# A change to a kernel

A Trainium2 kernel in Tile. Each change is traced through the code before it is run; then its result is given, and at the end why.

## The inputs

From the reference program:

~~~python
D_MODEL = 1024
BATCH = 1
SEQ = 512
DEPTH = 2
MIX_WIDTH = D_MODEL // 2
RET_HEAD_DIM = 128
RET_HEADS = MIX_WIDTH // RET_HEAD_DIM
RET_CHUNK = 128
ROPE_BASE = 10000.0
RWKV_HEAD_DIM = 64
RWKV_HEADS = MIX_WIDTH // RWKV_HEAD_DIM
DECAY_LORA = 64
AAA_LORA = 64
GATE_LORA = 128
CONV_WIDTH = 3
N_BRANCHES = 3
RET_COLS = 4 * MIX_WIDTH
RWKV_COLS = 3 * MIX_WIDTH + DECAY_LORA + AAA_LORA + GATE_LORA
CONV_COLS = 3 * MIX_WIDTH
IN_COLS = RET_COLS + RWKV_COLS + CONV_COLS
N_GROUPS = 4
EXPERTS_PER_GROUP = 8
N_EXPERTS = N_GROUPS * EXPERTS_PER_GROUP
EXPERT_FF = D_MODEL // 2
TOP_K = 2
MOE_BLOCK = 128
NORM_EPS = 1e-6
HEAD_NORM_EPS = 1e-5
RWKV_NORM_EPS = 64e-5
kernel_name = 'hybrid_retention_rwkv7_shortconv_hmoe_block'
F32 = jnp.float32
~~~

The reference program's inputs, by name, type and shape:

~~~text
x: float32 [1, 512, 1024]
c: float32 [1, 1024]
positions: int32 [1, 512]
norm1_g: float32 [2, 1024]
norm2_g: float32 [2, 1024]
final_norm_g: float32 [1024]
w_ada: float32 [2, 1024, 6144]
b_ada: float32 [2, 6144]
w_in: float32 [2, 1024, 5376]
w_gate: float32 [2, 1024, 3072]
b_gate: float32 [2, 3072]
ret_gn_g: float32 [2, 512]
rwkv_mu: float32 [2, 1792]
rwkv_w0: float32 [2, 512]
rwkv_w_lora: float32 [2, 64, 512]
rwkv_a0: float32 [2, 512]
rwkv_a_lora: float32 [2, 64, 512]
rwkv_g_lora: float32 [2, 128, 512]
rwkv_k_k: float32 [2, 512]
rwkv_k_a: float32 [2, 512]
rwkv_r_k: float32 [2, 8, 64]
rwkv_gn_g: float32 [2, 512]
conv_w: float32 [2, 3, 512]
w_branch: float32 [2, 3, 512, 1024]
w_o: float32 [2, 1024, 1024]
w_router_group: float32 [2, 1024, 4]
b_router_group: float32 [2, 4]
w_router_expert: float32 [2, 1024, 32]
b_router_expert: float32 [2, 32]
w_exp_gate: float32 [2, 32, 1024, 512]
w_exp_up: float32 [2, 32, 1024, 512]
w_exp_down: float32 [2, 32, 512, 1024]
~~~

## The kernel

This version passes the check below. Parts that the changes do not touch are left out, as marked.

~~~python
import math
from contextlib import ExitStack
import numpy as np
import concourse.bass as bass
import concourse.tile as tile
from concourse import mybir
F32 = mybir.dt.float32
F32R = mybir.dt.float32r
I32 = mybir.dt.int32
AF = mybir.ActivationFunctionType
OP = mybir.AluOpType
AX = mybir.AxisListType
PSUM = bass.MemoryType.PSUM
D = 1024
S = 512
L = 2
NT = S // 128
KB = D // 128
MW = 512
NE = 32
NG = 4
EG = 8
FF = 512
CAP = 64
RWKV0 = 2048
CONV0 = 2048 + 1792
CDEC = math.exp(-0.5)
BIG = 1.0e30
CW = {}
# ... lines 30 to 32 left out
    parts = {}
# ... lines 34 to 69 left out
CONSTS = _consts()
LG = [math.log1p(-(2.0 ** (-5.0 - h))) for h in range(4)]
VROWS = {}
def _vrows():
    o = 0
    for n, r in (("norm1_g", 8), ("norm2_g", 8), ("b_ada", 48), ("b_gate", 24), ("ret_gn_g", 4), ("rwkv_w0", 4),
                 ("rwkv_a0", 4), ("rwkv_k_k", 4), ("rwkv_k_a", 4), ("rwkv_r_k", 4), ("rwkv_gn_g", 4),
                 ("pad", 12), ("rwkv_mu", 14), ("conv_w", 12)):
        VROWS[n] = (o, r)
        o += r
    return o
NV = _vrows()
MERGE = [(d, i) for d in range(8) for i in (0, 2, 1)]
class Arena:
    count = 0
    def __init__(self, nc, base, start, size, bufs=1):
        self.nc, self.base, self.pos, self.end, self.bufs, self.tags = nc, base, start, start + size, bufs, {}
    def tile(self, shape, dt, tag=None, name=None, bufs=None):
        n = int(np.prod(shape[1:]))
        tag = tag or name
        bufs = bufs or self.bufs
        kind = F32R if dt == F32R else F32
        if tag not in self.tags:
            size = (n + 7) // 8 * 8
            slots = []
            for i in range(bufs):
                Arena.count += 1
                slots.append(self.nc.alloc_sbuf_tensor_at("%s_at%d" % (tag, Arena.count), [128, size], kind,
                                                          offset=self.base + 4 * (self.pos + size * i)).ap())
            self.tags[tag] = [slots, size, kind, 0]
            self.pos += size * bufs
            assert self.pos <= self.end, (tag, self.pos, self.end)
        t = self.tags[tag]
        assert n <= t[1] and bufs == len(t[0]) and kind == t[2], (tag, n, t[1], bufs)
        ap = t[0][t[3] % bufs][:shape[0], :n]
        t[3] += 1
        if dt != kind:
            ap = ap.bitcast(dt)
        if len(shape) > 2:
            names = ["d%d" % i for i in range(len(shape) - 1)]
            ap = ap.rearrange("p (%s) -> p %s" % (" ".join(names), " ".join(names)),
                              **{a: b for a, b in zip(names[1:], shape[2:])})
        return ap
    def __enter__(self):
        return self
    def __exit__(self, *a):
        return False
def _kb(a, b):
    return int(a * 256), int((b - a) * 256)
SB_ALL = 207.75
SB_CP = (0, 15.25)
SB_W = (15.25, 47.25)
SB_HT = (47.25, 79.25)
SB_X = (79.25, 95.25)
SB_MG = (95.25, 111.25)
SB_MT = (111.25, 143.25)
SB_YS = (143.25, 191.25)
SB_YIN = (191.25, 199.25)
SB_MISC = (199.25, 206.5)
SB_FILL = (206.5, 207.75)
SB_RING = tuple(47.25 + 8 * i for i in range(4)) + tuple(143.25 + 8 * i for i in range(6))
SB_LAST = (CW["i2"][0] + 7) // 8 * 8 / 256
SB_RING2 = (15.25, 23.25, 31.25, 191.25)
SB_XG = (39.25, 47.25)
SB_EXTRA = (27.25, 31.25)
SB_WX = (15.25, 19.25, 23.25, 31.25, 35.25, 191.25, 195.25)
AHEAD = 7
SB_MIX = (79.25, 207.75)
class Kern:
    def __init__(self, ctx, tc, I, out, dbg=None):
        self.tc, self.nc, self.I, self.out = tc, tc.nc, I, out
        self.dbg = dbg or {}
        e = ctx.enter_context
        self.base = (self.nc._sbuf_addr_for_side("left") + 31) // 32 * 32
        self.dr = e(tc.tile_pool(name="dr", bufs=1, space=bass.MemoryType.DRAM))
        self.ps = e(tc.tile_pool(name="ps", bufs=1, space=PSUM))
        self.cp = self.area(SB_CP)
        self.wp = self.area(SB_W, 4)
        self.early, self.ready, self.todo = {}, {}, []
        self.xres = self.area(SB_X).tile([128, NT, D], F32, name="x")
    def area(self, at, bufs=1):
        return Arena(self.nc, self.base, *_kb(*at), bufs=bufs)
    def c(self, name):
        o, n = CW[name]
        n1 = CW["i2"][0]
        return self.consts[0][:, o:o + n] if o < n1 else self.consts[1][:, o - n1:o - n1 + n]
    def psum(self, tag="sm"):
        return self.ps.tile([128, 512], F32, tag=tag, name="ps_" + tag, bufs={"mm": 2, "sm": 4, "rt": 2}[tag])
    def rsqrt(self, pool, x, n):
        nc = self.nc
        y = pool.tile([128, n], F32, tag="rsq_y%d" % n, name="rsq_y", bufs=2)
        s = pool.tile([128, n], F32, tag="rsq_s%d" % n, name="rsq_s", bufs=2)
        xh = pool.tile([128, n], F32, tag="rsq_x%d" % n, name="rsq_x", bufs=2)
        nc.vector.tensor_scalar(y.bitcast(I32), x.bitcast(I32), -0.5, float(0x5F3759DF), op0=OP.mult, op1=OP.add)
        nc.vector.tensor_scalar(xh, x, -0.5, None, op0=OP.mult)
        for _ in range(3):
            nc.vector.tensor_tensor(s, y, y, op=OP.mult)
            nc.vector.tensor_tensor(s, s, xh, op=OP.mult)
            nc.vector.scalar_tensor_tensor(y, s, 1.5, y, op0=OP.add, op1=OP.mult)
        return y
    def split(self, hi, lo, src, eng=None):
        nc = self.nc
        nc.scalar.activation(hi, src, AF.Copy)
        (eng or nc.vector).tensor_tensor(lo, src, hi.bitcast(F32), op=OP.subtract)
    def setup(self):
        nc, I = self.nc, self.I
        n0, n1 = CW["before"][0], CW["i2"][0]
        self.consts = [self.cp.tile([128, n], F32, name="consts%d" % i) for i, n in enumerate((n1, CONSTS.shape[1] - n1))]
        self.cv = [self.cp.tile([128, NV], F32, name="cv%d" % l) for l in range(L)]
# ... lines 179 to 181 left out
        self.cosT = self.cp.tile([128, S], F32, name="cosT")
        self.sinT = self.cp.tile([128, S], F32, name="sinT")
        self.scol = self.cp.tile([128, 8], F32, name="scol")
        for l in range(L):
            nc.scalar.dma_start(self.cv[l], I["vecs"][l])
        self.mod = [self.cp.tile([128, 48], F32, name="mod%d" % l) for l in range(L)]
        self.mod_a = [self.cp.tile([128, 8], F32, name="mod_a%d" % i) for i in range(2)]
        dram = lambda shape, name: self.dr.tile(shape, F32, name=name)
# ... lines 190 to 194 left out
    def x_src(self, l):
        return self.I["x"].rearrange("b s d -> (b s) d") if l == 0 else self.x_dram
    def col(self, l, name, i=0, n=1):
        o, r = VROWS[name]
        return self.cv[l][:, o + i:o + i + n]
    def rope_tables(self, pool):
        nc, I = self.nc, self.I
        pi = pool.tile([128, S], I32, name="posi")
        nc.sync.dma_start(pi, I["positions"].rearrange("b s -> (b s)")[None, :].to_broadcast([128, S]))
        a = pool.tile([128, S], F32, name="ang")
        nc.vector.tensor_copy(a, pi)
        nc.vector.tensor_scalar(a, a, self.c("invf"), None, op0=OP.mult)
        n = pool.tile([128, S], F32, name="nturn")
# ... lines 208 to 218 left out
        b = pool.tile([128, S], F32, name="angc")
        m = pool.tile([128, S], F32, name="angm")
# ... lines 221 to 225 left out
    def silu_c(self, pool):
        nc, I = self.nc, self.I
        cT = pool.tile([128, 8], F32, name="cT")
        nc.sync.dma_start(cT, I["c"])
        nc.scalar.activation(self.scol, cT, AF.Silu)
    def ada_load(self, pool, l, pieces):
        res = []
        for p in pieces:
            w = pool.tile([128, 2, 8, 128], F32, tag="w_ada", name="w_ada", bufs=8)
            self.nc.sync.dma_start(w, self.I["w_ada"][l, 2 * p:2 * p + 2].rearrange("b p k c -> p b k c"))
            res.append((p, w))
        return res
    def ada(self, pool, l, loaded):
        nc = self.nc
        rows = []
        for p, w in loaded:
# ... lines 242 to 246 left out
            r = pool.tile([128, 256], F32, tag="ada_rows", name="ada_rows", bufs=2)
# ... lines 248 to 254 left out
    def fill(self, n=1):
        nc = self.nc
        for _ in range(min(n, len(self.todo))):
            l, u = self.todo.pop(0)
            w = self.wp.tile([128, 8, 128], F32, tag="raw", name="w_ada")
            nc.sync.dma_start(w, self.I["w_ada"][l, u])
            nc.gpsimd.tensor_tensor(w, w, self.scol[:, :, None].to_broadcast([128, 8, 128]), op=OP.mult)
            acc = self.fp.tile([128, 128], F32, tag="acc", name="acc", bufs=2)
            nc.vector.tensor_reduce(acc, w.rearrange("p k c -> p c k"), axis=AX.X, op=OP.add)
            pc = self.psum("rt")
            nc.tensor.matmul(pc[:, :1], acc, self.c("ones")[:, :1], start=True, stop=True)
            nc.vector.tensor_tensor(self.mod[l][:, u:u + 1], pc[:, :1], self.col(l, "b_ada", u), op=OP.add)
    def mod_cols(self, l, which):
        nc = self.nc
        g = self.col(l, "norm1_g" if which == 0 else "norm2_g", 0, 8)
        sh = self.mod[l][:, 24 * which:24 * which + 8]
        sc = self.mod[l][:, 24 * which + 8:24 * which + 16]
        a = self.mod_a[which]
        nc.vector.scalar_tensor_tensor(a, sc, 1.0, g, op0=OP.add, op1=OP.mult)
        return a, sh
    def inv_rms(self, pool, ss, n):
        self.nc.vector.tensor_scalar(ss, ss, 1.0 / D, 1e-6, op0=OP.mult, op1=OP.add)
        return self.rsqrt(pool, ss, n)
    def wsplit(self, src, kblocks, eng=None, pool=None, bufs=2):
        nc, pool = self.nc, pool or self.wp
        raw = self.wp.tile([128, 8, 128], F32, tag="raw", name="raw")[:, :kblocks]
        nc.sync.dma_start(raw, src)
        hi = pool.tile([128, 8, 128], F32R, tag="whi", name="whi", bufs=bufs)[:, :kblocks]
        lo = pool.tile([128, 8, 128], F32R, tag="wlo", name="wlo", bufs=bufs)[:, :kblocks]
        self.split(hi, lo, raw, eng)
        return hi, lo
    def mm3(self, ps, w, x, kblocks):
        n, last = 0, 3 * kblocks - 1
        for k in range(kblocks):
            for a, b in ((0, 0), (0, 1), (1, 0)):
                self.nc.tensor.matmul(ps, w[a][:, k], x[b][:, k], start=n == 0, stop=n == last)
                n += 1
    def proj(self, l, name, col0, nblk, eng=None):
        for i in range(nblk):
            at = col0 + i * 128
            ps = self.ready.pop((name, l, at), None)
            if ps is None:
                w = self.early.pop((name, l, at), None) or self.wsplit(self.I[name][l, at // 128], 8, eng)
                ps = self.psum("mm")
                self.mm3(ps, w, self.hT, 8)
            yield ps
    def norm1(self, l):
# ... lines 302 to 305 left out
        hT = self.hT = (ht.tile([128, 8, S], F32R, name="hTh"), ht.tile([128, 8, S], F32R, name="hTl"))
        first = [RWKV0 + o for o in (3 * MW, 3 * MW + 128, MW, MW + 128)]
        w_in = lambda at: self.I["w_in"][l, at // 128]
        if l == 0:
# ... lines 310 to 317 left out
            ss = np_.tile([128, NT], F32, name="ss")
            for t in range(NT):
                junk = np_.tile([128, D], F32, tag="junk", name="junk")
# ... lines 321 to 330 left out
        R = np_.tile([128, S], F32, name="R")
        nc.scalar.activation(R, pr, AF.Copy)
        a, b = self.mod_a[0], self.mod[l][:, :8]
        def turned(k):
            pt = self.psum()
            for t in range(NT):
                nc.tensor.transpose(pt[:, t * 128:(t + 1) * 128], x[:, t, k * 128:(k + 1) * 128], c("ident"))
            return pt
        def parts(k, h):
            nc.scalar.activation(hT[0][:, k], h, AF.Identity, bias=b[:, k:k + 1])
            if k % 2:
                nc.scalar.activation(h, h, AF.Identity, bias=b[:, k:k + 1])
                nc.gpsimd.tensor_tensor(hT[1][:, k], h, hT[0][:, k].bitcast(F32), op=OP.subtract)
            else:
                nc.vector.scalar_tensor_tensor(hT[1][:, k], h, b[:, k:k + 1], hT[0][:, k].bitcast(F32),
                                               op0=OP.add, op1=OP.subtract)
        if l:
            self.mod_cols(l, 0)
            for k in range(8):
                h = np_.tile([128, S], F32, tag="h", name="h", bufs=4)
# ... lines 351 to 353 left out
        xr = np_.tile([128, 8, S], F32, name="xr")
# ... lines 355 to 357 left out
        for u in range(5):
# ... lines 359 to 365 left out
            for k in (2 * u, 2 * u + 1) if u < 4 else ():
                nc.vector.scalar_tensor_tensor(a[:, k:k + 1], self.mod[0][:, 8 + k:9 + k], 1.0, self.col(0, "norm1_g", k),
                                               op0=OP.add, op1=OP.mult)
                h = np_.tile([128, S], F32, tag="h", name="h", bufs=2)
# ... lines 370 to 374 left out
    def ss_rows(self, pool, ssx):
        ss = pool.tile([128, NT], F32, name="ss")
        self.nc.vector.tensor_tensor(ss, ssx[:, 0], ssx[:, 1], op=OP.add)
        return ss
    def dense(self, l):
# ... lines 380 to 382 left out
        def area(n, at=None, bufs=1):
            nonlocal o
            a = o if at is None else at
            o = max(o, a + n)
            return self.area((a, a + n), bufs)
# ... lines 388 to 404 left out
        self.hb = self.fp.tile([128, 24], F32, name="hb")
# ... lines 406 to 414 left out
    def put(self, i, b, y):
        self.nc.sync.dma_start(self.yd[i][b * 128:(b + 1) * 128], y)
    def ret(self, l, pool, between):
        nc, c = self.nc, self.c
        b2 = lambda tag: pool.tile([128, S], F32, tag=tag, name=tag)
        def blk(o, h):
            ps = next(self.proj(l, "w_in", o * MW + h * 128, 1, nc.gpsimd))
            self.fill()
            return ps
        A, B, C, Dt, E, F, G, H = "rA rB rC rD rE rF rG rH".split()
        for h in range(4):
# ... lines 426 to 492 left out
            gn = pool.tile([128, 1], F32, tag="gn", name="gn", bufs=2)
# ... lines 494 to 496 left out
    def head_norm(self, pool, out, cen, sq, ps, n, w, eps):
        nc = self.nc
        m = pool.tile([128, n], F32, tag="hn_m%d" % n, name="hn_m", bufs=2)
        nc.vector.tensor_reduce(m, ps, axis=AX.X, op=OP.add)
        nc.vector.tensor_scalar(m, m, 1.0 / w, None, op0=OP.mult)
        nc.vector.tensor_tensor(cen, ps, m[:, :, None].to_broadcast([128, n, w]), op=OP.subtract)
        nc.scalar.activation(sq, cen, AF.Square)
        v = pool.tile([128, n], F32, tag="hn_v%d" % n, name="hn_v", bufs=2)
        nc.vector.tensor_reduce(v, sq, axis=AX.X, op=OP.add)
        nc.vector.tensor_scalar(v, v, 1.0 / w, eps, op0=OP.mult, op1=OP.add)
        r = self.rsqrt(pool, v, n)
        nc.vector.tensor_tensor(out, cen, r[:, :, None].to_broadcast([128, n, w]), op=OP.mult)
    def conv(self, l, pool):
        nc = self.nc
        def blk(o, b):
            ps = next(self.proj(l, "w_in", CONV0 + o * MW + b * 128, 1, nc.gpsimd))
            self.fill()
            return ps
        for b in range(4):
            u, o = [pool.tile([128, S], F32, tag=t, name=t) for t in ("cA", "cB")]
# ... lines 517 to 530 left out
    def shifted(self, l, ps, blk, o):
        nc = self.nc
        mu = self.col(l, "rwkv_mu", blk)
        nc.scalar.activation(o, ps, AF.Copy, scale=self.omu[:, blk:blk + 1])
        nc.vector.scalar_tensor_tensor(o[:, 1:], ps[:, :S - 1], mu, o[:, 1:], op0=OP.mult, op1=OP.add)
        return o
    def rwkv(self, l, rw):
        nc, c, I = self.nc, self.c, self.I
        sm, b2p = rw["sm"], rw["b2"]
        b2 = lambda tag, bufs=1: b2p.tile([128, S], F32, tag=tag, name=tag, bufs=bufs)
        self.omu = sm.tile([128, 14], F32, name="omu")
        nc.vector.tensor_scalar(self.omu, self.col(l, "rwkv_mu", 0, 14), -1.0, 1.0, op0=OP.mult, op1=OP.add)
        half = sm.tile([128, 16], F32, name="halfc")
# ... lines 544 to 556 left out
        self.tts = rw["tts"].tile([128, 16, 64], F32, name="tts")
# ... lines 558 to 561 left out
    def rwkv_half(self, l, hf, rw, b2, half, wal, gl, wa, gd):
        nc, c, I = self.nc, self.c, self.I
        tts, sm = self.tts, rw["sm"]
        Lt = rw["lt"].tile([128, 4, 8, 64], F32, name="Lt")
        X = rw["x"].tile([128, 4, 8, 128], F32, name="X")
        WV = rw["wv"].tile([128, 4, 8, 128], F32, name="WV")
# ... lines 568 to 576 left out
        for b in range(2):
# ... lines 578 to 581 left out
            sg = ek.tile([128, 8, 65], F32, tag="e0", name="sg")
# ... lines 583 to 585 left out
            Lc = ek.tile([128, 8, 65], F32, tag="e1", name="Lc")
            nc.vector.tensor_tensor_scan(Lc.rearrange("p c t -> p (c t)"), c("scan"), sg.rearrange("p c t -> p (c t)"),
                                         0.0, op0=OP.mult, op1=OP.add)
            dd = sm.tile([128, 8], F32, tag="dd", name="dd", bufs=2)
            nc.vector.tensor_tensor(dd, Lc[:, :, 64], Lc[:, :, 32], op=OP.subtract)
            nc.vector.tensor_tensor(dd[:, :7], dd[:, :7], Lc[:, 1:, 32], op=OP.add)
            Dm = ek.tile([128, 8, 65], F32, tag="e2", name="Dm")
            nc.vector.tensor_tensor(Dm, Lc, Lc[:, :, 32:33].to_broadcast([128, 8, 65]), op=OP.subtract)
            E = ek.tile([128, 8, 65], F32, tag="e3", name="E")
# ... lines 595 to 611 left out
            rn = sm.tile([128, 8], F32, tag="rn", name="rn", bufs=2)
# ... lines 613 to 622 left out
            KR = rw["kr"].tile([128, 3, S], F32, tag="KR", name="KR", bufs=2)
            KRs.append(KR)
            Kb = ek.tile([128, 4, 2, 2, 64], F32, tag="Kb", name="Kb")
# ... lines 626 to 635 left out
            rk = sm.tile([128, 128], F32, tag="rk", name="rk", bufs=1)
# ... lines 637 to 686 left out
        P = pt_.tile([64, 32, 32], F32, tag="P", name="P")
        T = pt_.tile([64, 32, 32], F32, tag="T", name="T")
        tmp = pt_.tile([64, 32 * 32], F32, tag="tmp", name="tmp")
# ... lines 690 to 698 left out
        TT = pt_.tile([64, 32, 32], F32, tag="P", name="TT")
# ... lines 700 to 702 left out
        TA = b2("Ei").rearrange("p (n s) -> p n s", s=32)
# ... lines 704 to 733 left out
        GQ = rw["gq"].tile([128, 2, 8, 128], F32, name="GQ")
# ... lines 735 to 747 left out
        H = hsp.tile([128, 2, 8, 64], F32, name="H")
# ... lines 749 to 755 left out
        SS = hsp.tile([128, 8, 2, 64], F32, name="SS")
# ... lines 757 to 764 left out
        YN = hsp.tile([128, 2, 4, 2, 64], F32, name="YN")
# ... lines 766 to 789 left out
    def gate(self, l, mg, d, i, eng=None):
        ps, = self.proj(l, "w_gate", i * D + d * 128, 1, eng)
        self.fill()
        tg = mg.tile([128, S], F32, tag="b2", name="b2")
        self.nc.scalar.activation(tg, ps, AF.Tanh, scale=0.5, bias=self.hb[:, i * 8 + d:i * 8 + d + 1])
        return tg
    def merge(self, l, mg, gates):
        nc, I, c = self.nc, self.I, self.c
        mt, ys, yi = self.area(SB_MT), self.area(SB_YS), self.area(SB_YIN)
        ms_ = self.misc = self.area(SB_MISC)
        b2 = lambda: mg.tile([128, S], F32, tag="b2", name="b2")
# ... lines 801 to 804 left out
        wrt = ms_.tile([128, 8, NG + NE], F32, name="wrt")
        nc.scalar.dma_start(wrt, I["w_router"][l])
        brt = ms_.tile([1, NG + NE], F32, name="brt")
        nc.scalar.dma_start(brt, I["b_router"][l][None, :])
        yS = []
        for i in (0, 2, 1):
            hi = ys.tile([128, 4, S], F32R, name="yh%d" % i)
            lo = ys.tile([128, 4, S], F32R, name="yl%d" % i)
            y = yi.tile([128, 4, S], F32, name="yin")
# ... lines 814 to 818 left out
        mT = (mt.tile([128, 8, S], F32R, name="mTh"), mt.tile([128, 8, S], F32R, name="mTl"))
# ... lines 820 to 838 left out
        cb = ms_.tile([128, NG + NE], F32, name="cb")
# ... lines 840 to 843 left out
        def spread(out, col, scale=1.0):
            n = out.shape[1]
            dg = op_.tile([128, 256], F32, tag="dg", name="dg", bufs=2)[:, :n].rearrange("p (k e) -> p k e", e=128)
            nc.vector.tensor_tensor(dg, c("ident")[:, None, :].to_broadcast([128, n // 128, 128]),
                                    self.mod[l][:, col:col + n // 128][:, :, None].to_broadcast([128, n // 128, 128]),
                                    op=OP.mult)
            pg = self.psum()[:, :n]
            nc.tensor.matmul(pg, c("ones"), dg.rearrange("p k e -> p (k e)"), start=True, stop=True)
            nc.scalar.activation(out, pg, AF.Copy, scale=scale)
        g2b = ms_.tile([128, D], F32, name="g2b")
        ss = ms_.tile([128, 4, NT], F32, name="ss")
        raw = ms_.tile([128, NT, NG + NE], F32, name="rawlg")
        nc.vector.memset(raw, 0.0)
        def turn(q, t):
            pt = self.psum()[:, :256]
            for j in range(2):
                nc.tensor.transpose(pt[:, j * 128:(j + 1) * 128], x[:, t, q * 256 + j * 128:q * 256 + (j + 1) * 128], c("ident"))
            xT = op_.tile([128, 256], F32, tag="xT", name="xT", bufs=2)
            nc.scalar.activation(xT, pt, AF.Copy)
            return q, t, xT
        def logits(q, t, xT):
            pl = self.psum()[:, :NG + NE]
            for j in range(2):
                nc.tensor.matmul(pl, xT[:, j * 128:(j + 1) * 128], wrt[:, 2 * q + j], start=j == 0, stop=j == 1)
            nc.vector.tensor_tensor(raw[:, t], raw[:, t], pl, op=OP.add)
        new, turned = [], []
        def behind(n):
            while len(turned) > n:
                logits(*turned.pop(0))
            while len(new) > n:
                turned.append(turn(*new.pop(0)))
        for q in range(4):
            hi, lo = (places[q % 2].tile([128, 8, 256], F32R, tag=n, name=n) for n in ("oh", "ol"))
            for j in range(2):
                w = self.wp.tile([128, 8, 128], F32, tag="raw", name="raw")
# ... lines 879 to 881 left out
            g1b = op_.tile([128, 256], F32, tag="g1b", name="g1b", bufs=2)
            spread(g1b, 16 + 2 * q, 0.5)
            spread(g2b[:, q * 256:(q + 1) * 256], 40 + 2 * q)
            for t in range(NT):
# ... lines 886 to 894 left out
                u = op_.tile([128, 256], F32, tag="u", name="u", bufs=2)
# ... lines 896 to 906 left out
        self.rawlg, self.cb, self.g2b = raw, cb, g2b
        if "xm" in self.dbg:
            nc.sync.dma_start(self.dbg["xm"].rearrange("(t p) d -> p t d", p=128), x)
    def moe(self, l):
        nc, I, c = self.nc, self.I, self.c
        ms_, x, r = self.misc, self.xres, self.r2
        a, b = self.mod_a[1], self.mod[l][:, 24:32]
        mt = self.area(SB_MT)
        xh = mt.tile([128, NT, D], F32R, name="xh")
        xl = mt.tile([128, NT, D], F32R, name="xl")
        rp = self.area((SB_MG[0] + 9, SB_MG[1]))
        lg = ms_.tile([128, NT, NG + NE], F32, name="lg")
        for t in range(NT):
            nc.vector.scalar_tensor_tensor(lg[:, t], self.rawlg[:, t], r[:, t:t + 1], self.cb, op0=OP.mult, op1=OP.add)
        pos, late = self.route(self.area(SB_FILL), rp, lg)
        xs, cut = self.area(SB_XG, 2), D - 256
        for t in range(NT):
            xr = xs.tile([128, D], F32, tag="xr", name="xr")
            nc.scalar.activation(xr, x[:, t], AF.Copy, scale=r[:, t:t + 1])
            nc.scalar.activation(xh[:, t], x[:, t], AF.Copy, scale=r[:, t:t + 1])
            nc.gpsimd.tensor_tensor(xl[:, t, :cut], xr[:, :cut], xh[:, t, :cut].bitcast(F32), op=OP.subtract)
        mp = self.mp = self.area(SB_MG)
        self.xgp = self.area(SB_XG)
        self.loaded, self.l = {}, l
        self.ring = [self.area((o, o + 8)) for o in SB_RING + SB_RING2 + ((SB_LAST,) if l == L - 1 else ())]
        self.env = (l, x, a, b, self.g2b, xh, xl)
        self.order = []
        for e in range(0, NE, 2):
            self.order += [(e + j, i) for j in range(2) for i in range(4)]
            self.order += [(e + j, i) for i in (4, 5) for j in range(2)]
        self.nload = self.slot = 0
        half = len(self.order) // 2
        self.narrow = range(half - 8, half + AHEAD)
        up = lambda e: lambda k: self.weight(e, k // 2)[:, k % 2]
        for g in range(8):
            oh = mp.tile([128, NT, 4, CAP], F32R, tag="oh", name="oh")
            for t in range(NT):
                nc.vector.tensor_tensor(oh[:, t], c("iota64")[:, None, :].to_broadcast([128, 4, CAP]),
                                        pos[:, t, 4 * g:4 * g + 4][:, :, None].to_broadcast([128, 4, CAP]), op=OP.is_equal)
            if g == 0:
                for t in range(NT):
                    nc.vector.scalar_tensor_tensor(xl[:, t, cut:], x[:, t, cut:], r[:, t:t + 1],
                                                   xh[:, t, cut:].bitcast(F32), op0=OP.mult, op1=OP.subtract)
            xg = self.gather(oh.rearrange("p t e s -> p t (e s)"), 4 * CAP)
            for q in range(2):
                hT = []
                es = [4 * g + 2 * q + j for j in range(2)]
                for j in range(2):
                    o = (2 * q + j) * CAP
                    hT.append(self.expert_up(lambda k, o=o: xg(k)[:, o:o + CAP], up(es[j])))
                    if not es[j]:
                        wt, nxt, cum = late()
                ohp = oh[:, :, 2 * q:2 * q + 2].rearrange("p t e s -> p t (e s)")
                wcol = [[wt[:, t, es[j]:es[j] + 1] for t in range(NT)] for j in range(2)]
                if g == 3 and q == 1:
                    plans = self.extra_plan(pos, wt, nxt, cum)
                self.expert_down(hT, lambda j, f, es=es: self.weight(es[j], 4 + f // 2)[:, f % 2], ohp, wcol,
                                 last=g == 7 and q == 1)
            if g == 3:
                while self.nload < self.narrow[-1] + 1:
                    self.fetch()
                self.extra(*plans)
        if "x" in self.dbg:
            nc.sync.dma_start(self.dbg["x"].rearrange("(t p) d -> p t d", p=128), x)
        if l == L - 1:
            self.final(x)
        else:
            for t in range(NT):
                nc.scalar.dma_start(self.x_dram[t * 128:(t + 1) * 128], x[:, t])
    def fetch(self):
        nc, I, l = self.nc, self.I, self.l
        n = len(SB_RING) if self.nload in self.narrow else len(self.ring)
        ring = self.ring[self.slot % n]
        self.slot = (self.slot % n + 1) % n
        e, part = self.order[self.nload]
        self.nload += 1
        t = ring.tile([128, 2048], F32, tag="w", name="w")
        nc.sync.dma_start(t, I["w_exp"][l, e, part])
        if part < 4:
            t = t.rearrange("p (k u f) -> p k u f", u=2, f=FF)
        else:
            t = t.rearrange("p (k d) -> p k d", d=D)
        self.loaded[e, part] = t
    def weight(self, e, part):
        while (e, part) not in self.loaded:
            self.fetch()
        return self.loaded[e, part]
    def route(self, op, rp, lg):
# ... lines 995 to 997 left out
        def small(n):
            num[0] += 1
            return rp.tile([128, NT] + n, F32, tag="r%d" % num[0], name="rt")
# ... lines 1001 to 1004 left out
        def first_max(v, m, n, desc, o):
            top = small([m // NT])
            nc.vector.tensor_reduce(flat(top), v, axis=AX.X, op=OP.max)
            d = desc[:, None, :].to_broadcast([128, m, n])
            tt(o, v, on(flat(top), m, n), op=OP.is_equal)
            tt(o, o, d, op=OP.mult)
            i = small([m // NT])
            nc.vector.tensor_reduce(flat(i), o, axis=AX.X, op=OP.max)
            tt(o, d, on(flat(i), m, n), op=OP.is_equal)
            return top
        M = NT * NG
        v1, v2, o1, o2, oh = [small([NE]) for _ in range(5)]
# ... lines 1017 to 1026 left out
        tt(oh, o1, o2, op=OP.add)
        pr = self.psum()[:, :NT * NE].rearrange("p (t e) -> p t e", e=NE)
        nc.tensor.matmul(flat(pr), c("before"), flat(oh), start=True, stop=False)
# ... lines 1030 to 1032 left out
        pos = op.tile([128, NT, NE], F32, name="pos")
        nc.vector.scalar_tensor_tensor(pos, pr, 1.0, oh, op0=OP.add, op1=OP.mult)
        ts(pos, pos, -1.0, None, op0=OP.add)
        def late():
            ex = small([NG])
            tt(ex, lgg, on(flat(gm), NT, NG), op=OP.subtract)
            nc.scalar.activation(ex, ex, AF.Exp)
            pg = small([1])
            nc.vector.tensor_reduce(flat(pg), ex, axis=AX.X, op=OP.add)
            nc.vector.reciprocal(pg, pg)
            w2, w1 = small([NG]), small([NG])
            tt(w2, m2, m1, op=OP.subtract)
            nc.scalar.activation(w2, w2, AF.Exp)
            ts(w1, w2, 1.0, None, op0=OP.add)
            nc.vector.reciprocal(w1, w1)
            tt(w1, w1, pg.to_broadcast([128, NT, NG]), op=OP.mult)
            tt(w2, w2, w1, op=OP.mult)
            wt = op.tile([128, NT, NE], F32, name="wt")
            tt(v3(wt), v3(o1), on(flat(w1), M, EG), op=OP.mult)
            tt(v3(v2), v3(o2), on(flat(w2), M, EG), op=OP.mult)
            tt(wt, wt, v2, op=OP.add)
            pc = self.psum()[:, :NE]
            for u in range(NT):
                nc.tensor.matmul(pc, c("ones"), oh[:, u], start=u == 0, stop=u == NT - 1)
            cnt = small([EG])
            cnt = flat(cnt)
            nc.vector.tensor_copy(cnt, pc)
            nxt = op.tile([128, NE], F32, name="nxt")
            ts(nxt, cnt, float(CAP), None, op0=OP.is_gt)
            for m in range(2, S // CAP):
                nc.vector.scalar_tensor_tensor(nxt, cnt, float(CAP * m), nxt, op0=OP.is_gt, op1=OP.add)
            cum = op.tile([128, NE], F32, name="cum")
            nc.vector.tensor_tensor_scan(cum, c("ones")[:, :NE], nxt, 0.0, op0=OP.mult, op1=OP.add)
            return wt, nxt, cum
        return pos, late
    def gather(self, oh, n):
        nc = self.nc
        l, x, a, b, g2b, xh, xl = self.env
        xg = self.xgp.tile([128, 8, 4 * CAP], F32, tag="xg", name="xg")[:, :, :n]
        made = [0]
        def part(k):
            pg = self.psum()[:, :n]
            po = pg.rearrange("p (a s) -> p a s", s=oh.shape[-1])
            i = 0
            for t in range(NT):
                for src in (xh, xl):
                    nc.tensor.matmul(po if len(oh.shape) == 4 else pg, src[:, t, k * 128:(k + 1) * 128], oh[:, t], start=i == 0, stop=i == 7)
                    i += 1
            nc.scalar.activation(xg[:, k], pg, AF.Identity, scale=a[:, k:k + 1], bias=b[:, k:k + 1])
        def get(k):
            while made[0] < min(8, k + 3):
                part(made[0])
                made[0] += 1
            return xg[:, k]
        return get
    def expert_up(self, xg, wgu):
        nc, c, mp = self.nc, self.c, self.mp
        ph = self.psum("mm")
        for k in range(8):
            for j in range(2):
                nc.tensor.matmul(ph[64 * j:64 * j + 64].rearrange("p (u f) -> p u f", u=2), xg(k),
                                 wgu(k)[:, :, 256 * j:256 * j + 256], start=k == 0, stop=k == 7)
        h = mp.tile([128, 256], F32, tag="h", name="h")
        nc.scalar.activation(h, ph[:, :256], AF.Silu)
        nc.vector.tensor_tensor(h, h, ph[:, 256:], op=OP.mult)
        pt = self.psum()[:, :256]
        for q in range(2):
            nc.tensor.transpose(pt[:, q * 128:(q + 1) * 128], h[:, q * 128:(q + 1) * 128], c("ident"))
        hT = mp.tile([128, 2, 2, CAP], F32, tag="hT", name="hT", bufs=3)
        nc.scalar.activation(hT.rearrange("p q j s -> p (q j s)"), pt, AF.Copy)
        return hT
    def expert_down(self, hT, wd, oh, wcol, last=False):
        nc, c, mp = self.nc, self.c, self.mp
        l, x, a, b, g2b, xh, xl = self.env
        ohT = mp.tile([128, S], F32R, tag="ohT", name="ohT")
        pt = self.psum()
        for t in range(NT):
            nc.tensor.transpose(pt[:, t * 128:(t + 1) * 128], oh[:, t].bitcast(F32), c("ident"))
        nc.scalar.activation(ohT, pt, AF.Copy)
        pw = self.psum()
        for j in range(2):
            for t in range(NT):
                nc.tensor.matmul(pw[64 * j:64 * j + 64, :1], oh[:, t, 64 * j:64 * j + 64].bitcast(F32), wcol[j][t],
                                 start=t == 0, stop=t == 3)
        ws = self.misc.tile([128, 1], F32, tag="ws", name="ws", bufs=2)
        nc.vector.tensor_copy(ws, pw[:, :1])
        pys = [self.psum("rt") for _ in range(2)]
        for f in range(4):
            for n in range(2):
                for j in range(2):
                    nc.tensor.matmul(pys[n][64 * j:64 * j + 64], hT[j][:, f % 2, f // 2], wd(j, f)[:, 512 * n:512 * n + 512],
                                     start=f == 0, stop=f == 3)
        if last:
            mp = self.area((SB_YIN[0] - 8, SB_YIN[1]))
            self.ssx = self.misc.tile([128, 2, NT], F32, name="ssx")
        def scaled(n):
            y = mp.tile([128, 512], F32, tag="y", name="y")
            nc.vector.scalar_tensor_tensor(y, pys[n], ws, g2b[:, n * 512:(n + 1) * 512], op0=OP.mult, op1=OP.mult)
            yh = mp.tile([128, 512], F32R, tag="yh", name="yh", bufs=1 + last)
            yl = mp.tile([128, 512], F32R, tag="yl", name="yl", bufs=1 + last)
            self.split(yh, yl, y)
            return yh, yl
        def back(n, t, yh, yl):
            px = self.psum()
            nc.tensor.matmul(px, ohT[:, t * 128:(t + 1) * 128], yh, start=True, stop=False)
            nc.tensor.matmul(px, ohT[:, t * 128:(t + 1) * 128], yl, start=False, stop=True)
            xs = x[:, t, n * 512:(n + 1) * 512]
            nc.vector.tensor_tensor(xs, xs, px, op=OP.add)
            if last:
                nc.scalar.activation(px, xs, AF.Square, accum_out=self.ssx[:, n, t:t + 1])
        if last:
            ys = [scaled(n) for n in range(2)]
            for t in range(NT):
                for n in range(2):
                    back(n, t, *ys[n])
        else:
            for n in range(2):
                y = scaled(n)
                for t in range(NT):
                    back(n, t, *y)
    def extra_plan(self, pos, wt, nxt, cum):
        nc, c = self.nc, self.c
        sp = self.area(SB_EXTRA)
        cur = sp.tile([128, 1], F32, name="cur")
        nc.vector.memset(cur, 0.0)
        ni = sp.tile([128, 2], I32, name="ni")
        nc.vector.tensor_copy(ni[:, 0:1], cum[:, NE - 1:NE])
        lo, sel, b0 = (sp.tile([128, NE], F32, name=n) for n in ("lo", "sel", "b0"))
        ev = sp.tile([128, 2], F32, name="ev")
        wq, pq, wn = (sp.tile([128, NT], F32, name=n) for n in ("wq", "pq", "wn"))
        tmp = [sp.tile([128, NT, NE], F32, name="tmp" + n) for n in "ab"]
        oh = sp.tile([128, NT, 2 * CAP], F32R, name="ohx")
        nc.vector.tensor_scalar(oh, c("before")[:, None, :].to_broadcast([128, NT, 2 * CAP]), 0.0, None, op0=OP.mult)
        nc.vector.tensor_tensor(lo, cum, nxt, op=OP.subtract)
        def plan():
            nc.vector.tensor_scalar(sel, lo, cur, None, op0=OP.is_le)
            nc.vector.tensor_scalar(b0, cum, cur, None, op0=OP.is_gt)
            nc.vector.tensor_tensor(sel, sel, b0, op=OP.mult)
            nc.vector.tensor_tensor(b0, sel, c("desc32"), op=OP.mult)
            nc.vector.tensor_reduce(ev[:, 0:1], b0, axis=AX.X, op=OP.add)
            nc.vector.tensor_scalar(ev[:, 0:1], ev[:, 0:1], -1.0, float(NE), op0=OP.mult, op1=OP.add)
            nc.vector.tensor_scalar(ev[:, 0:1], ev[:, 0:1], float(NE - 1), None, op0=OP.min)
            nc.vector.tensor_copy(ni[:, 1:2], ev[:, 0:1])
            nc.vector.tensor_tensor(b0, sel, lo, op=OP.mult)
            nc.vector.tensor_reduce(ev[:, 1:2], b0, axis=AX.X, op=OP.add)
            nc.vector.tensor_tensor(ev[:, 1:2], cur, ev[:, 1:2], op=OP.subtract)
            nc.vector.tensor_scalar(ev[:, 1:2], ev[:, 1:2], 1.0, float(CAP), op0=OP.add, op1=OP.mult)
            sb = sel[:, None, :].to_broadcast([128, NT, NE])
            nc.vector.tensor_tensor(tmp[0], wt, sb, op=OP.mult)
            nc.vector.tensor_reduce(wn, tmp[0], axis=AX.X, op=OP.add)
            nc.vector.tensor_tensor(tmp[1], pos, sb, op=OP.mult)
            nc.vector.tensor_reduce(pq, tmp[1], axis=AX.X, op=OP.add)
            nc.vector.tensor_scalar(pq, pq, ev[:, 1:2], None, op0=OP.subtract)
            nc.vector.tensor_scalar(cur, cur, 1.0, None, op0=OP.add)
        def begin():
            nc.vector.tensor_tensor(oh[:, :, :CAP], c("iota64")[:, None, :].to_broadcast([128, NT, CAP]),
                                    pq[:, :, None].to_broadcast([128, NT, CAP]), op=OP.is_equal)
            nc.vector.tensor_copy(wq, wn)
            return oh, wq
        plan()
        return ni, plan, begin
    def extra(self, ni, plan, begin):
        tc, nc, I, l = self.tc, self.nc, self.I, self.l
        nv = nc.values_load(ni[0:1, 0:1], min_val=0, max_val=2 * S // CAP)
        with tc.For_i(0, nv, 1):
            ex = nc.sync.value_load(ni[0:1, 1:2], min_val=0, max_val=NE - 1)
            at = I["w_exp"][l][bass.ds(ex, 1)].rearrange("a i p w -> (a i p) w")
            places = [self.area((o, o + 4)) for o in SB_WX]
            made = {}
            def load(i):
                if i not in made:
                    t = places[i % len(places)].tile([128, D], F32, tag="wx", name="wx")
                    nc.sync.dma_start(t, at[i // 2 * 128:i // 2 * 128 + 128, i % 2 * D:i % 2 * D + D])
                    made[i] = t
                return made[i]
            oh, wq = begin()
            xg = self.gather(oh[:, :, None, :].to_broadcast([128, NT, 2, 2 * CAP]), 4 * CAP)
            xg(7)
            hT = self.expert_up(lambda k: xg(k)[:, :CAP], lambda k: load(k).rearrange("p (u f) -> p u f", u=2))
            plan()
            wcol = [wq[:, t:t + 1] for t in range(NT)]
            self.expert_down([hT, hT], lambda j, f: load(8 + f), oh, [wcol, wcol])
    def final(self, x):
        nc, I = self.nc, self.I
        mp = self.area((SB_MG[0], SB_MT[1]))
        fg = mp.tile([128, D], F32, name="fg")
        nc.scalar.dma_start(fg, I["final_norm_g"][None, :].to_broadcast([128, D]))
        out = self.out.rearrange("b s d -> (b s) d")
        for t0, n in ((0, NT - 1), (NT - 1, 1)):
            ss = mp.tile([128, n], F32, name="ss%d" % n)
            nc.vector.tensor_tensor(ss, self.ssx[:, 0, t0:t0 + n], self.ssx[:, 1, t0:t0 + n], op=OP.add)
            r = self.inv_rms(mp, ss, n)
            for t in range(n):
                o = mp.tile([128, D], F32, tag="fo", name="fo", bufs=4)
                nc.vector.scalar_tensor_tensor(o, x[:, t0 + t], r[:, t:t + 1], fg, op0=OP.mult, op1=OP.mult)
                nc.sync.dma_start(out[(t0 + t) * 128:(t0 + t + 1) * 128], o)
_INS = ["x", "c", "positions", "norm1_g", "norm2_g", "final_norm_g", "w_ada", "b_ada", "w_in", "w_gate", "b_gate",
# ... lines 1230 to 1232 left out
def layout(inputs):
    a = {n: np.asarray(inputs[n]) for n in _INS}
    def blocks(w):
        s = w.shape
        w = w.reshape(s[:-2] + (s[-2] // 128, 128, s[-1] // 128, 128))
        n = w.ndim
        return w.transpose(tuple(range(n - 4)) + (n - 2, n - 3, n - 4, n - 1))
    rows = []
    for n in VROWS:
        o, r = VROWS[n]
        rows.append(np.zeros((L, r, 128), np.float32) if n == "pad" else a[n].reshape(L, r, 128))
    res = {n: a[n] for n in ("x", "positions", "final_norm_g", "rwkv_g_lora")}
    for n in ("w_ada", "w_in", "w_gate", "w_branch", "w_o"):
# ... lines 1246 to 1258 left out
def body(tc, I, out, dbg=None):
    with ExitStack() as ctx:
        k = Kern(ctx, tc, I, out, dbg)
        k.setup()
        for l in range(L):
            k.dense(l)
            k.moe(l)
def kernel(**inputs):
# ... lines 1267 to 1270 left out
    for n, a in layout(inputs).items():
        arrays["in_%s_dram" % n] = a
        I[n] = nc.dram_tensor("in_%s_dram" % n, a.shape, mybir.dt.from_np(a.dtype), kind="ExternalInput").ap()
    out = nc.dram_tensor("out_0_dram", (1, S, D), F32, kind="ExternalOutput").ap()
# ... lines 1275 to 1279 left out
~~~

## The check

Each version is built for the chip and then run in the instruction-level simulator with its race detector on. The run must end, and the outputs must be finite and agree with the reference within bounds. A version can fail by a data race, a semaphore race, a deadlock, NaN or inf, wrong values, a read of memory that it has not written, or a refusal by the build. The simulator fills memory that was never written with NaN and refuses most reads of bytes that still belong to an earlier tile. Tile gives a tile its slot at its first write; tiles of one tag take their slots in the order in which the code first writes them, while other ready work may be reordered; a deadlock over slots is found when the kernel is built.

## Change 1, to the kernel above

~~~diff
--- before.py
+++ after.py
@@ -127,12 +127,13 @@
 SB_YIN = (191.25, 199.25)
 SB_MISC = (199.25, 206.5)
 SB_FILL = (206.5, 207.75)
-SB_RING = tuple(47.25 + 8 * i for i in range(4)) + tuple(143.25 + 8 * i for i in range(6))
+SB_RING = tuple(47.25 + 8 * i for i in range(4)) + tuple(143.25 + 8 * i for i in range(5))
+SB_PARTS = (183.25, 199.25)
 SB_LAST = (CW["i2"][0] + 7) // 8 * 8 / 256
-SB_RING2 = (15.25, 23.25, 31.25, 191.25)
+SB_RING2 = (15.25, 23.25, 31.25)
 SB_XG = (39.25, 47.25)
 SB_EXTRA = (27.25, 31.25)
-SB_WX = (15.25, 19.25, 23.25, 31.25, 35.25, 191.25, 195.25)
+SB_WX = (15.25, 19.25, 23.25, 31.25, 35.25)
 AHEAD = 7
 SB_MIX = (79.25, 207.75)
 class Kern:
@@ -937,35 +938,48 @@
         self.nload = self.slot = 0
         half = len(self.order) // 2
         self.narrow = range(half - 8, half + AHEAD)
-        up = lambda e: lambda k: self.weight(e, k // 2)[:, k % 2]
-        for g in range(8):
-            oh = mp.tile([128, NT, 4, CAP], F32R, tag="oh", name="oh")
+        mp.tile([128, 256], F32, tag="h", name="h")
+        mp.tile([128, 2, 2, CAP], F32, tag="hT", name="hT", bufs=3)
+        self.parts = self.area(SB_PARTS)
+        self.ssx = ms_.tile([128, 2, NT], F32, name="ssx")
+        up = lambda e, xg, o: self.expert_up(lambda k: xg(k)[:, o:o + CAP], lambda k: self.weight(e, k // 2)[:, k % 2])
+        def slots(g):
+            oh = mp.tile([128, NT, 4, CAP], F32R, tag="oh", name="oh", bufs=2)
             for t in range(NT):
                 nc.vector.tensor_tensor(oh[:, t], c("iota64")[:, None, :].to_broadcast([128, 4, CAP]),
                                         pos[:, t, 4 * g:4 * g + 4][:, :, None].to_broadcast([128, 4, CAP]), op=OP.is_equal)
-            if g == 0:
-                for t in range(NT):
-                    nc.vector.scalar_tensor_tensor(xl[:, t, cut:], x[:, t, cut:], r[:, t:t + 1],
-                                                   xh[:, t, cut:].bitcast(F32), op0=OP.mult, op1=OP.subtract)
-            xg = self.gather(oh.rearrange("p t e s -> p t (e s)"), 4 * CAP)
+            return oh
+        late_xl = lambda: [nc.vector.scalar_tensor_tensor(xl[:, t, cut:], x[:, t, cut:], r[:, t:t + 1],
+                                                          xh[:, t, cut:].bitcast(F32), op0=OP.mult, op1=OP.subtract)
+                           for t in range(NT)]
+        oh = slots(0)
+        late_xl()
+        xg = self.gather(oh.rearrange("p t e s -> p t (e s)"), 4 * CAP)
+        for g in range(8):
+            done = []
             for q in range(2):
+                es = [4 * g + 2 * q + j for j in range(2)]
                 hT = []
-                es = [4 * g + 2 * q + j for j in range(2)]
                 for j in range(2):
-                    o = (2 * q + j) * CAP
-                    hT.append(self.expert_up(lambda k, o=o: xg(k)[:, o:o + CAP], up(es[j])))
+                    hT.append(up(es[j], xg, (2 * q + j) * CAP))
                     if not es[j]:
                         wt, nxt, cum = late()
+                if not q and g < 7:
+                    nxt_oh = slots(g + 1)
                 ohp = oh[:, :, 2 * q:2 * q + 2].rearrange("p t e s -> p t (e s)")
                 wcol = [[wt[:, t, es[j]:es[j] + 1] for t in range(NT)] for j in range(2)]
                 if g == 3 and q == 1:
                     plans = self.extra_plan(pos, wt, nxt, cum)
-                self.expert_down(hT, lambda j, f, es=es: self.weight(es[j], 4 + f // 2)[:, f % 2], ohp, wcol,
-                                 last=g == 7 and q == 1)
+                done.append(self.expert_down(hT, lambda j, f, es=es: self.weight(es[j], 4 + f // 2)[:, f % 2], ohp, wcol))
+            oh = nxt_oh
+            if g not in (3, 7):
+                xg = self.gather(oh.rearrange("p t e s -> p t (e s)"), 4 * CAP, 8)
+            self.back(done, g == 7)
             if g == 3:
                 while self.nload < self.narrow[-1] + 1:
                     self.fetch()
                 self.extra(*plans)
+                xg = self.gather(oh.rearrange("p t e s -> p t (e s)"), 4 * CAP, 8)
         if "x" in self.dbg:
             nc.sync.dma_start(self.dbg["x"].rearrange("(t p) d -> p t d", p=128), x)
         if l == L - 1:
@@ -1065,7 +1079,7 @@
             nc.vector.tensor_tensor_scan(cum, c("ones")[:, :NE], nxt, 0.0, op0=OP.mult, op1=OP.add)
             return wt, nxt, cum
         return pos, late
-    def gather(self, oh, n):
+    def gather(self, oh, n, ahead=3):
         nc = self.nc
         l, x, a, b, g2b, xh, xl = self.env
         xg = self.xgp.tile([128, 8, 4 * CAP], F32, tag="xg", name="xg")[:, :, :n]
@@ -1080,10 +1094,11 @@
                     i += 1
             nc.scalar.activation(xg[:, k], pg, AF.Identity, scale=a[:, k:k + 1], bias=b[:, k:k + 1])
         def get(k):
-            while made[0] < min(8, k + 3):
+            while made[0] < min(8, k + ahead):
                 part(made[0])
                 made[0] += 1
             return xg[:, k]
+        get(0)
         return get
     def expert_up(self, xg, wgu):
         nc, c, mp = self.nc, self.c, self.mp
@@ -1101,10 +1116,10 @@
         hT = mp.tile([128, 2, 2, CAP], F32, tag="hT", name="hT", bufs=3)
         nc.scalar.activation(hT.rearrange("p q j s -> p (q j s)"), pt, AF.Copy)
         return hT
-    def expert_down(self, hT, wd, oh, wcol, last=False):
+    def expert_down(self, hT, wd, oh, wcol):
         nc, c, mp = self.nc, self.c, self.mp
         l, x, a, b, g2b, xh, xl = self.env
-        ohT = mp.tile([128, S], F32R, tag="ohT", name="ohT")
+        ohT = mp.tile([128, S], F32R, tag="ohT", name="ohT", bufs=2)
         pt = self.psum()
         for t in range(NT):
             nc.tensor.transpose(pt[:, t * 128:(t + 1) * 128], oh[:, t].bitcast(F32), c("ident"))
@@ -1122,34 +1137,29 @@
                 for j in range(2):
                     nc.tensor.matmul(pys[n][64 * j:64 * j + 64], hT[j][:, f % 2, f // 2], wd(j, f)[:, 512 * n:512 * n + 512],
                                      start=f == 0, stop=f == 3)
-        if last:
-            mp = self.area((SB_YIN[0] - 8, SB_YIN[1]))
-            self.ssx = self.misc.tile([128, 2, NT], F32, name="ssx")
-        def scaled(n):
-            y = mp.tile([128, 512], F32, tag="y", name="y")
-            nc.vector.scalar_tensor_tensor(y, pys[n], ws, g2b[:, n * 512:(n + 1) * 512], op0=OP.mult, op1=OP.mult)
-            yh = mp.tile([128, 512], F32R, tag="yh", name="yh", bufs=1 + last)
-            yl = mp.tile([128, 512], F32R, tag="yl", name="yl", bufs=1 + last)
-            self.split(yh, yl, y)
-            return yh, yl
-        def back(n, t, yh, yl):
-            px = self.psum()
-            nc.tensor.matmul(px, ohT[:, t * 128:(t + 1) * 128], yh, start=True, stop=False)
-            nc.tensor.matmul(px, ohT[:, t * 128:(t + 1) * 128], yl, start=False, stop=True)
-            xs = x[:, t, n * 512:(n + 1) * 512]
-            nc.vector.tensor_tensor(xs, xs, px, op=OP.add)
-            if last:
-                nc.scalar.activation(px, xs, AF.Square, accum_out=self.ssx[:, n, t:t + 1])
-        if last:
-            ys = [scaled(n) for n in range(2)]
-            for t in range(NT):
-                for n in range(2):
-                    back(n, t, *ys[n])
-        else:
+        ys = []
+        for n in range(2):
+            yh, yl = (self.parts.tile([128, 512], F32R, tag=tag, name=tag, bufs=4) for tag in ("yh", "yl"))
+            y = pys[n]
+            nc.vector.scalar_tensor_tensor(y, y, ws, g2b[:, n * 512:(n + 1) * 512], op0=OP.mult, op1=OP.mult)
+            nc.scalar.activation(yh, y, AF.Copy)
+            nc.vector.tensor_tensor(yl, y, yh.bitcast(F32), op=OP.subtract)
+            ys.append((yh, yl))
+        return ohT, ys
+    def back(self, done, last=False):
+        nc, x = self.nc, self.env[1]
+        for t in range(NT):
             for n in range(2):
-                y = scaled(n)
-                for t in range(NT):
-                    back(n, t, *y)
+                px = self.psum()
+                i = 0
+                for ohT, ys in done:
+                    for y in ys[n]:
+                        nc.tensor.matmul(px, ohT[:, t * 128:(t + 1) * 128], y, start=i == 0, stop=i == 2 * len(done) - 1)
+                        i += 1
+                xs = x[:, t, n * 512:(n + 1) * 512]
+                nc.vector.tensor_tensor(xs, xs, px, op=OP.add)
+                if last:
+                    nc.scalar.activation(px, xs, AF.Square, accum_out=self.ssx[:, n, t:t + 1])
     def extra_plan(self, pos, wt, nxt, cum):
         nc, c = self.nc, self.c
         sp = self.area(SB_EXTRA)
@@ -1211,7 +1221,7 @@
             hT = self.expert_up(lambda k: xg(k)[:, :CAP], lambda k: load(k).rearrange("p (u f) -> p u f", u=2))
             plan()
             wcol = [wq[:, t:t + 1] for t in range(NT)]
-            self.expert_down([hT, hT], lambda j, f: load(8 + f), oh, [wcol, wcol])
+            self.back([self.expert_down([hT, hT], lambda j, f: load(8 + f), oh, [wcol, wcol])])
     def final(self, x):
         nc, I = self.nc, self.I
         mp = self.area((SB_MG[0], SB_MT[1]))
~~~

### Trace

1. Hunks in order.
- Constants: `SB_RING` drops from 10 to 9 places, `SB_RING2` from 4 to 3, `SB_WX` from 7 to 5. `SB_PARTS` is new at 183.25 to 199.25 KiB.
- `moe`: tags `h` and `hT` are reserved early. `oh` gets two slots through `slots(g)`. `ssx` is allocated here. The next group's gather is issued before `self.back(done, ...)`, except around g = 3.
- `gather`: gains `ahead=3` and a closing `get(0)`.
- `expert_down`: `ohT` gets two slots. `y` now lives in PSUM tag `rt`, and `yh`/`yl` go to `self.parts` with four slots each. It returns `ohT, ys`.
- `back`: a method that accumulates all of `done` into one `sm` bank per (t, n).
- `extra`: calls `back` on a one-element list.

2. Space in `SB_MG`, which is near its limit. The area has 16 × 256 = 4096 words: `h` 256, `hT` 3 × 256 = 768, `oh` 2 × 1024 = 2048, `ohT` 2 × 512 = 1024. The sum is exactly 4096, and `assert self.pos <= self.end` allows equality. `SB_PARTS` also has 4096 words, and 4 × 512 twice is 4096. In `SB_MISC`, `ssx` was already allocated once per layer in the old `last` branch, so the total there is unchanged.

3. Does the new `SB_MG` layout destroy live routing data? `rp` starts 9 KiB into the area. `h` is at 0 to 1, `hT` at 1 to 4, `oh` slot 0 at 4 to 8, `oh` slot 1 at 8 to 12 and `ohT` at 12 to 16. `slots(0)` writes below 9, so the `rp` tiles that `late()` reads survive. `late()` runs after expert 0's up, and `nxt_oh = slots(g + 1)` stands after the j loop. Without the early reservation of `h` and `hT`, `oh` would have started at 0. The later readers use `pos`, `wt`, `nxt` and `cum`, which are in `SB_FILL`: 128 + 128 + 32 + 32 = 320 words, its full size. Closed by the position of `late()`.

4. Does the two-slot `oh` overwrite a group still in use? At g = 0, `oh` is slot 0, and `slots(1)` fills slot 1 before the downs. At g = 1, `slots(2)` fills slot 0, whose readers (gather of 0 and the `ohp` transposes and weight sums of group 0) all precede it. At g = 7 no new `slots` call is made, so `oh = nxt_oh` rebinds the same tile and nothing gathers from it. `back` reads `ohT`, not `oh`. Middle trip g = 3: `slots(4)` is written before `extra`, and `extra` uses its own `ohx`, so slot 0 is intact for the gather after it.

5. Is `xg` overwritten early? `SB_XG` holds one tile of 8 × 256 words. The group's ups finish reading it before the next gather. `ahead=8` makes `get(0)` write all eight parts, and later `xg(k)` only reads. At g = 3 the gather comes after `self.extra(*plans)`, because the loop body reuses the same memory. In the loop, `get(0)` makes three parts and `xg(7)` the other five. The gather reads `xh` and `xl`, never `x`, so issuing it before `back` changes no value. `late_xl()` reads `x` before any `back`.

6. The weight rings. Nine narrow places cover 47.25 to 79.25 and 143.25 to 183.25, and the wide three cover 15.25 to 39.25. None touches `SB_PARTS`. `order` has 192 entries, half is 96, and `narrow` is 88 to 102.
- `extra_plan` writes 27.25 to 31.25 at g = 3, q = 1. Every load with index below 88 ends with (14, 3), and both ups 14 and 15 are already coded before it.
- Loads 92 to 95 (down parts) use places 0 to 8.
- The fetch up to index 102 adds seven loads, 96 to 102, in consecutive places modulo 9, so they do not collide.
- Load 103 is (17, 3), asked for after 102 was used.

In the down, (e, 4) and (e+1, 4) are live together; consecutive places keep them apart.

7. `SB_WX` with five places. `load(i)` is on demand: k = 0 to 7 in the up, 8 + f in the down, one live at a time. Load 5 reuses place 0 after k = 0 was read. The places 15.25 to 27.25 and 31.25 to 39.25 miss `SB_EXTRA`. No stale `made` entry is read back.

8. `yh`/`yl`/`ohT` lifetimes. Per group, q = 0 takes `yh` slots 0 and 1, and q = 1 takes 2 and 3; `ohT` takes 0 and 1. `back(done)` reads all four before the next group's downs are written. At g = 3, `extra` takes two `yh` slots and one `ohT`; g = 4 then takes `yh` 2, 3, 0, 1 and `ohT` 1, 0, still distinct. Reuse is a write after a read at the same address, which Tile orders from access history. `ws` has two slots and is consumed within its own down.

9. Operands. `nc.vector.scalar_tensor_tensor(y, y, ws, g2b[...])` has one PSUM tensor input, one SBUF input, a pointer scalar and a 4-byte PSUM output. The Trainium skill's PSUM page allows VectorE 4-byte PSUM writes and at most one PSUM tensor input, which holds. Exact in-place access has no offset between read and write, and the 2-port split needs SBUF on both sides. `nc.scalar.activation(yh, y, AF.Copy)` reads PSUM; `yl` reads `y` from PSUM and `yh` from SBUF. The ScalarE read and the later VectorE read of one bank are serialized through `yh`. Both matmul operands of `back` are F32R and were written as F32R.

10. PSUM groups. In `back` with two entries, `i` runs 0 to 3: start at 0, stop at 3. In `extra` it runs 0 to 1. One group owns its whole bank. In the downs, the j = 0 and j = 1 groups start separately, but on partitions 0 to 63 and 64 to 127, so on different quadrants. The skill's PSUM page makes the zero region bank × quadrants, so neither clears the other.

11. Can slots deadlock? The banks are `mm` 2, `sm` 4, `rt` 2. Each `pys` pair ends at its `yl` subtraction. Those wait on `yh` slots freed by the previous `back`, which stands earlier in the code. `px` waits on `yh`/`yl`, whose producers do not wait on any later `sm` tile. Each gather bank is freed by its activation. No cycle appears.

12. `ssx` and the end. `back(done, g == 7)` squares each (n, t) after that block's only addition of the group, so all eight columns are written. `final` reads them under `self.ssx`. Layer 1's `ss_rows` call is in left-out lines; `ssx` stays in `SB_MISC`, 64 bytes from its old place. `final` lays `fg` and `fo` over `SB_MG`; those writes follow the `ohT` reads in code.

13. Values. Four products (two pairs, high and low) are summed in fp32 PSUM before one add to `x`, where there were two adds. Only rounding order moves.

14. Weighing. No step led to a fault. The riskiest new access is `slots(1)` over `rp`, closed by `late()` standing before it. Residual doubt lies in left-out lines and in the exactly filled areas. The forecast is a pass.

Verdict before the run: it passes the check (chance of passing: 87 in 100).

### Result

The version passed the check. It also gave the right result on a Trainium2 chip.

## Why change 1 passed

A near version read memory that it had not written, or went out of bounds:

~~~text
RuntimeError: Attempt to read data for sbuf tensor hT_at201_5808 (id: 206) accessed memory that's potentially conflicting with
  - r2_at178_5628 (line 97, 
~~~

From that version to this one:

~~~diff
--- before.py
+++ after.py
@@ -939,4 +939,6 @@
         half = len(self.order) // 2
         self.narrow = range(half - 8, half + AHEAD)
+        mp.tile([128, 256], F32, tag="h", name="h")
+        mp.tile([128, 2, 2, CAP], F32, tag="hT", name="hT", bufs=3)
         self.parts = self.area(SB_PARTS)
         self.ssx = ms_.tile([128, 2, NT], F32, name="ssx")
@@ -955,5 +957,4 @@
         xg = self.gather(oh.rearrange("p t e s -> p t (e s)"), 4 * CAP)
         for g in range(8):
-            nxt_oh = slots(g + 1) if g < 7 else None
             done = []
             for q in range(2):
@@ -964,4 +965,6 @@
                     if not es[j]:
                         wt, nxt, cum = late()
+                if not q and g < 7:
+                    nxt_oh = slots(g + 1)
                 ohp = oh[:, :, 2 * q:2 * q + 2].rearrange("p t e s -> p t (e s)")
                 wcol = [[wt[:, t, es[j]:es[j] + 1] for t in range(NT)] for j in range(2)]
~~~

The easiest place to break is `SB_MG`, where `rp` starts 9 KiB in and still holds routing tiles until `late()` has run.

The near version's first tile in `mp` was `oh`, with two slots at 0 to 8 KiB. `h` then fell at 8 to 9 and `hT` at 9 to 12, inside `rp`. Expert 0's `hT` is written before `late()`, and `late()` then works in `rp`. The message names `hT` and `r2`, a tag of the form `"r%d" % num[0]`. Likely `r2` is `v2`, which `late()` writes in `tt(v3(v2), v3(o2), on(flat(w2), M, EG), op=OP.mult)`; the numbering hangs partly on left-out lines. The later `hT` read in `expert_down` is refused.

In the passing version the bare `mp.tile(...)` calls fix `h` at 0 to 1 and `hT` at 1 to 4, below `rp`. `oh` slot 1 then lies at 8 to 12 and would itself cross `rp`, so `nxt_oh = slots(g + 1)` stands after `late()`. `ohT`, at 12 to 16, is first written in `expert_down`, later still.

The deciding rules are the code's `Arena`, which places a tag at its first `tile()` call, and the check's refusal of another tile's bytes.

The trace in hindsight. The forecast was right. Step 3 decided it: it gave the layout with `rp` at 9 and put `slots(1)` after `late()`. It did not follow the layout without the reservation as far as `hT` at 9 to 12, the near version's fault.

Step 6 leaves out the `SB_LAST` place that the second layer adds; its offset rests on left-out lines. Step 12 rests on left-out lines for the `ss_rows` call, as it says.

The result settles the doubt about the exactly filled areas: 256 + 768 + 2048 + 1024 = 4096 words in `SB_MG`, and 2 × 4 × 512 = 4096 in `SB_PARTS`. The build's slot question in step 11 is settled too, and the chip run gave right values.

To carry over. When a change adds slots to an area that overlaps another still in use, recompute every tile's offset in order of first `tile()` call, and compare each tile's first write with the last use of the tiles beneath it.
